# A change to a kernel

A Trainium2 kernel in Tile for eight cores. Each change is traced through the code before it is run; then its result is given, and at the end why.

## The inputs

From the reference program:

~~~python
D_MODEL = 1024
BATCH = 1
SEQ = 256
DEPTH = 2
N_MIXERS = 2
MIX_WIDTH = 2 * D_MODEL
EPS = 1e-6
MEM_LEN = 256
MEM_HEADS = 4
MEM_WIDTH = MIX_WIDTH // 4
MEM_HEAD_DIM = MEM_WIDTH // MEM_HEADS
SSD_HEAD_DIM = 64
SSD_INNER = MIX_WIDTH - MEM_WIDTH
SSD_HEADS = SSD_INNER // SSD_HEAD_DIM
SSD_GROUPS = 4
SSD_HEADS_PER_GROUP = SSD_HEADS // SSD_GROUPS
SSD_STATE = 128
SSD_CONV = 4
SSD_CHUNK = 128
SSD_CONV_DIM = SSD_INNER + 2 * SSD_GROUPS * SSD_STATE
SSD_IN = SSD_INNER + SSD_CONV_DIM + SSD_HEADS + MEM_WIDTH
SB_HEAD_DIM = 128
SB_WIDTH = MIX_WIDTH - MEM_WIDTH
SB_HEADS = SB_WIDTH // SB_HEAD_DIM
SB_BLOCK = 128
SB_IN = 3 * SB_WIDTH + MEM_WIDTH
FFN_HIDDEN = ((-(-8 * D_MODEL // 3) + 255) // 256) * 256
N_SSD_LAYERS = (DEPTH + 1) // 2
N_SB_LAYERS = DEPTH // 2
kernel_name = "hybrid_ssd_stickbreak_memxattn_trunk"
~~~

The reference program's inputs, by name, type and shape, before any split over the cores:

~~~text
x: bfloat16 [1, 256, 1024]
mem: bfloat16 [1, 256, 1024]
mix_norm_g: bfloat16 [2, 1024]
ffn_norm_g: bfloat16 [2, 1024]
mem_norm_g: bfloat16 [1024]
mem_w_kv: bfloat16 [2, 1024, 1024]
mem_q_norm_g: bfloat16 [2, 128]
mem_k_norm_g: bfloat16 [2, 128]
ssd_w_in: bfloat16 [1, 1024, 4632]
ssd_conv_w: bfloat16 [1, 4, 2560]
ssd_conv_b: bfloat16 [1, 2560]
ssd_dt_bias: bfloat16 [1, 24]
ssd_a_log: bfloat16 [1, 24]
ssd_d: bfloat16 [1, 24]
ssd_norm_g: bfloat16 [1, 1536]
ssd_w_out: bfloat16 [1, 2048, 1024]
sb_w_in: bfloat16 [1, 1024, 5120]
sb_q_norm_g: bfloat16 [1, 128]
sb_k_norm_g: bfloat16 [1, 128]
sb_w_out: bfloat16 [1, 2048, 1024]
ffn_w_gate_up: bfloat16 [2, 1024, 5632]
ffn_w_down: bfloat16 [2, 2816, 1024]
~~~

## The kernel

This version passes the check below.

~~~python
from concourse import mybir
import concourse.bass as bass
AF = mybir.ActivationFunctionType
ALU = mybir.AluOpType
AX = mybir.AxisListType
BF = mybir.dt.bfloat16
FH = mybir.dt.float16
F32 = mybir.dt.float32
I32 = mybir.dt.int32
GROUP = [list(range(8))]
EPS = 1e-6
NEG = -1.0e30
YS = 2.0**-4
SS = 2.0**-4
SET_LN = "natural_log_exp_and_others"
SET_TANH = "exp_and_others"
SET_SILU = "silu_and_others"
def input_shard_spec():
    return {}
def kernel(tc, ins, outs):
    nc = tc.nc
    with tc.sbuf_pool(name="w", bufs=1) as wp, tc.sbuf_pool(name="act", bufs=1) as ap, tc.psum_pool(
        name="ps", bufs=8
    ) as pp:
        rx = {}
        for n in ("m0", "m1", "f00", "f01", "s0", "s1", "f10", "f11"):
            rx[n] = ap.tile([128, 1024], FH, name="rx_" + n)
        for b in range(2):
            rx[f"y{b}"] = ap.tile([128, 1026], FH, name=f"rx_y{b}")
        for n in ("F0", "S", "F1"):
            for b in range(2):
                rx[f"{n}{b}"] = ap.tile([128, 8, 128], FH, name=f"rx_{n}{b}")
        for b in range(2):
            rx[f"o{b}"] = ap.tile([128, 1024], BF, name=f"rx_o{b}")
        with tc.collective(replica_groups=GROUP, shared_outs=[t[:] for t in rx.values()], sems=len(rx)) as cc:
            sems = dict(zip(rx, cc.sems))
            def a2a(name, msg):
                dst, src = rx[name][:], msg[:]
                if name[0] == "y":
                    dst, src = dst.bitcast(I32), src.bitcast(I32)
                inc = cc.remote_dma_broadcast_einops(dst, src, remote_sem=sems[name], rearrange="R (S i) f -> S (R i) f")
                cc.wait_inc(sems[name], inc, acquire=[rx[name][:]])
            def gather(name, src, pattern):
                inc = cc.remote_dma_broadcast_einops(rx[name][:], src, remote_sem=sems[name], repeat=pattern)
                cc.wait_inc(sems[name], inc, acquire=[rx[name][:]])
            with tc.manual_schedule():
                body(tc, nc, ins, outs[0], wp, ap, pp, rx, a2a, gather)
def run(*gens):
    live = list(gens)
    while live:
        for g in list(live):
            if next(g, "end") == "end":
                live.remove(g)
def body(tc, nc, ins, out, wp, ap, pp, rx, a2a, gather):
    mm = nc.tensor.matmul
    tp = nc.tensor.transpose
    sp = nc.sync
    gp = nc.gpsimd
    aq = nc.scalar
    act = nc.scalar.activation
    vec = nc.vector
    isq = 128.0**-0.5
    def bank(name, dt=F32):
        return pp.tile([128, 512 if dt == F32 else 1024], dt, name=name, tag="bank")
    def sb(name, shape, dt=FH, tag=None, bufs=1):
        if tag:
            return ap.tile(shape, dt, name=name, tag=tag, bufs=bufs)
        return ap.tile(shape, dt, name=name)
    def wt(name, shape, dt=BF):
        return wp.tile(shape, dt, name=name)
    nc.scalar.preload_act_table_set(SET_LN)
    x_tok = sb("x_tok", [128, 2, 1024], BF, tag="xt")
    for b in range(2):
        sp.dma_start(out=x_tok[:, b, :], in_=ins["x"][0][128 * b : 128 * b + 128, :])
    mem_tok = sb("mem_tok", [128, 2, 1024], BF)
    for b in range(2):
        sp.dma_start(out=mem_tok[:, b, :], in_=ins["mem"][0][128 * b : 128 * b + 128, :])
    vr = [wt(f"vr{i}", [n, 128]) for i, n in enumerate((16, 16, 8))]
    aq.dma_start(out=vr[0][:], in_=ins["mix_norm_g"].rearrange("l (k p) -> (l k) p", p=128))
    aq.dma_start(out=vr[2][:], in_=ins["mem_norm_g"].rearrange("(k p) -> k p", p=128))
    hd_rows = wt("hd_rows", [8, 128])
    aq.dma_start(out=hd_rows[0:2, :], in_=ins["mem_q_norm_g"][:, :])
    aq.dma_start(out=hd_rows[2:4, :], in_=ins["mem_k_norm_g"][:, :])
    aq.dma_start(out=hd_rows[4:5, :], in_=ins["sb_q_norm_g"][:, :])
    aq.dma_start(out=hd_rows[5:6, :], in_=ins["sb_k_norm_g"][:, :])
    pid = sp.partition_id()
    par = pid % 2
    jj = pid // 2
    j64 = sp.snap(jj * 128)
    queue = []
    def load(dst, src, depth=0):
        i = sp.dma_start(out=dst, in_=src)
        if depth:
            tc.add_manual_dep(i.ins, queue[-depth].ins.name, mybir.DependencyInfo(mybir.DependencyClass.Sync, mybir.DependencyReason.DATA), reason="few loads in flight beside the exchanges")
        queue.append(i)
    def cols(t, lo, src, width, c0, depth=0, parts=1):
        sv = src[:, bass.ds(c0, width)].rearrange("(k p) c -> p k c", p=128)
        n = 8 // parts
        for i in range(parts):
            load(t[:, i * n : i * n + n, lo : lo + width], sv[:, i * n : i * n + n, :], depth)
    w_in = ins["ssd_w_in"][0]
    XS0, B0, C0, DT0, QM0 = 1536, 3072, 3584, 4096, 4120
    wA = wt("wA", [128, 8, 768])
    wdt = wt("wdt", [128, 8, 3])
    wkv = [(wt(f"wk{l}", [128, 8, 128]), wt(f"wv{l}", [128, 8, 64])) for l in range(2)]
    wo0 = wt("wo0", [128, 2, 1024])
    so = ins["ssd_w_out"][0]
    def kv_load(l, depth=0):
        cols(wkv[l][0], 0, ins["mem_w_kv"][l], 128, j64, depth)
        cols(wkv[l][1], 0, ins["mem_w_kv"][l], 64, 64 * pid + 512, depth)
    cols(wdt, 0, w_in, 3, DT0 + 3 * pid)
    cols(wA, 0, w_in, 192, XS0 + 192 * pid)
    cols(wA, 192, w_in, 64, 192 * pid + 128)
    cw_x = wt("cw_x", [5, 192])
    cw_b = wt("cw_b", [5, 128])
    cw_c = wt("cw_c", [5, 128])
    for t, c0, n in ((cw_x, 192 * pid, 192), (cw_b, j64 + 1536, 128), (cw_c, j64 + 2048, 128)):
        sp.dma_start(out=t[0:4, :], in_=ins["ssd_conv_w"][0][:, bass.ds(c0, n)])
    kv_load(0)
    cols(wA, 640, w_in, 128, QM0 + j64)
    cols(wA, 384, w_in, 128, B0 + j64)
    cols(wA, 512, w_in, 128, C0 + j64)
    cols(wA, 256, w_in, 128, 192 * pid)
    load(wo0[0:64, 1, :], so[bass.ds(64 * pid + 1536, 64), :])
    load(wo0[:, 0, :], so[bass.ds(192 * pid, 128), :])
    load(wo0[64:128, 1, :], so[bass.ds(192 * pid + 128, 64), :])
    wgu = [wt(f"wgu{l}", [128, 8, 704]) for l in range(2)]
    wdn = [wt(f"wdn{l}", [128, 3, 1024]) for l in range(2)]
    def ffn_load(l, depth):
        for h in range(2):
            cols(wgu[l], 352 * h, ins["ffn_w_gate_up"][l], 352, 352 * pid + 2816 * h, depth, 2)
        s = ins["ffn_w_down"][l]
        load(wdn[l][:, 0, :], s[bass.ds(352 * pid, 128), :], depth)
        load(wdn[l][:, 1, :], s[bass.ds(352 * pid + 128, 128), :], depth)
        load(wdn[l][0:96, 2, :], s[bass.ds(352 * pid + 256, 96), :], depth)
    ffn_load(0, 4)
    kv_load(1, 4)
    sbw = ins["sb_w_in"][0]
    full = sp.snap(192 * pid + 64 * par)
    shar = sp.snap(384 * jj + 64 * par + 128)
    shar_h = sp.snap(384 * jj + 128)
    wS = wt("wS", [128, 8, 640])
    wV = wt("wV", [128, 8, 192])
    wo1 = wt("wo1", [128, 2, 1024])
    cols(wS, 0, sbw, 128, full, 4)
    cols(wS, 128, sbw, 128, shar_h, 4)
    gate_t = wt("gate_t", [1, 2], FH)
    def loads_after(name):
        queue.append(sp.dma_start(out=gate_t[:, 0:1], in_=rx[name][0:1, 0, 0:1]))
    def sb_loads():
        loads_after("F01")
        for lo, width, c0, t in (
            (256, 128, full + 1536, wS),
            (384, 128, shar_h + 1536, wS),
            (512, 128, j64 + 4608, wS),
            (0, 128, full + 3072, wV),
            (128, 64, shar + 3072, wV),
        ):
            cols(t, lo, sbw, width, c0)
        s = ins["sb_w_out"][0]
        load(wo1[:, 0, :], s[bass.ds(full, 128), :])
        load(wo1[64:128, 1, :], s[bass.ds(shar, 64), :])
        load(wo1[0:64, 1, :], s[bass.ds(64 * pid + 1536, 64), :])
    ident = wt("ident", [128, 128])
    ones = wt("ones", [128, 256])
    eps_t = wt("eps_t", [128, 1], F32)
    halves = wt("halves", [1, 256])
    mhalf = wt("mhalf", [128, 2], F32)
    upper = wt("upper", [128, 128])
    lower = wt("lower", [128, 128])
    identh = wt("identh", [128, 128], FH)
    nlower = wt("nlower", [128, 128])
    nones = wt("nones", [128, 128])
    zero_t = wt("zero_t", [128, 128])
    negm = wt("negm", [128, 128])
    identf = wt("identf", [128, 128], F32)
    pairf = wt("pairf", [128, 128], F32)
    pr = wt("pr", [128, 4, 16], F32)
    eye16 = wt("eye16", [128, 16], FH)
    e16f = wt("e16f", [128, 16], F32)
    vec.memset(ident[:], 0.0)
    vec.memset(ones[:], 1.0)
    vec.memset(eps_t[:], EPS)
    vec.memset(halves[:], 0.5)
    vec.memset(mhalf[:], -0.5)
    vec.memset(nones[:], -1.0)
    vec.memset(zero_t[:], 0.0)
    gp.affine_select(out=ident[:], in_=ident[:], compare_op=ALU.not_equal, fill=1.0, base=0, pattern=[[-1, 128]], channel_multiplier=1)
    vec.tensor_copy(identh[:], ident[:])
    vec.tensor_copy(identf[:], ident[:])
    vec.tensor_reduce(out=e16f[:], in_=identf[:].rearrange("p (r i) -> p i r", r=8), axis=AX.X, op=ALU.add)
    vec.tensor_copy(eye16[:], e16f[:])
    vec.tensor_reduce(out=pr[:], in_=identf[:].rearrange("p (q r i) -> p q i r", q=4, r=2), axis=AX.X, op=ALU.add)
    vec.tensor_copy(pairf[:].rearrange("p (q r i) -> p q r i", q=4, r=2), pr[:].unsqueeze(2).to_broadcast([128, 4, 2, 16]))
    gpid = gp.partition_id()
    gj = gp.snap((gpid // 2) * 128)
    cb_x = wt("cb_x", [1, 192])
    cb_b = wt("cb_b", [1, 128])
    cb_c = wt("cb_c", [1, 128])
    hsel = wt("hsel", [1, 3, 3])
    ng_rows = wt("ng_rows", [3, 64])
    for i, k in enumerate(("ssd_dt_bias", "ssd_a_log", "ssd_d")):
        gp.dma_start(out=hsel[:, i, :], in_=ins[k][:, bass.ds(3 * gpid, 3)])
    cbs = ((cw_x, cb_x, 192 * gpid, 192), (cw_b, cb_b, gj + 1536, 128), (cw_c, cb_c, gj + 2048, 128))
    for t, tb, c0, n in cbs:
        gp.dma_start(out=tb[:], in_=ins["ssd_conv_b"][:, bass.ds(c0, n)])
    gp.affine_select(out=upper[:], in_=ones[:, 0:128], compare_op=ALU.is_ge, fill=0.0, base=0, pattern=[[1, 128]], channel_multiplier=-1)
    gp.affine_select(out=lower[:], in_=ones[:, 0:128], compare_op=ALU.is_gt, fill=0.0, base=0, pattern=[[-1, 128]], channel_multiplier=1)
    gp.affine_select(out=negm[:], in_=zero_t[:], compare_op=ALU.is_gt, fill=NEG, base=0, pattern=[[1, 128]], channel_multiplier=-1)
    u_t = {}
    for nme in ("x1", "x2", "b", "c"):
        u_t[nme] = sb("u_" + nme, [128, 260])
        gp.memset(u_t[nme][:, 0:4], 0.0)
    gp.dma_start(out=ng_rows[:], in_=ins["ssd_norm_g"][:, bass.ds(192 * gpid, 192)].rearrange("o (h p) -> (o h) p", p=64))
    gp.dma_start(out=vr[1][:], in_=ins["ffn_norm_g"].rearrange("l (k p) -> (l k) p", p=128))
    x_own = sb("x_own", [16, 2, 1024], BF, tag="xt")
    for b in range(2):
        gp.dma_start(out=x_own[:, b, :], in_=ins["x"][0][bass.ds(16 * gpid + 128 * b, 16), :])
    def fill(n):
        if n:
            p = bank(f"fill{tc_count()}")
            for _ in range(n):
                mm(p[:, 0:256], lhsT=ones[:, 0:128], rhs=ones[:, 0:256], start=True, stop=True)
    cnt = [0]
    def tc_count():
        cnt[0] += 1
        return cnt[0]
    def rstd(out_ap, src, scale, tmp):
        act(tmp, src, AF.Ln, scale=scale, bias=eps_t[:])
        act(out_ap, tmp, AF.Exp, scale=-0.5)
    def rstd_pool(src, n, scale, name):
        t = sb(name, [128, n], F32)
        vec.tensor_scalar(out=t[:], in0=src, scalar1=scale, scalar2=EPS, op0=ALU.mult, op1=ALU.add)
        r = sb(name + "_r", [128, n], F32)
        gp.tensor_tensor(out=r[:], in0=t[:], in1=mhalf[:, 0:n], op=ALU.pow)
        return r
    gT = wt("gT", [128, 40], F32)
    def gains(i, c0, n):
        vT = bank(f"vT{i}", BF)
        tp(vT[:, 0:n], vr[i][:], ident[0:n, 0:n])
        vec.tensor_copy(gT[:, c0 : c0 + n], vT[:, 0:n])
    def squares(src, name, on_act):
        ss = sb(name + "ss", [128, 2], F32)
        for b in range(2):
            scr = sb(f"{name}scr{b}", [128, 1024], BF, tag="scr", bufs=2)
            if on_act[b]:
                act(scr[:], src[:, b, :], AF.Square, accum_out=ss[:, b : b + 1])
            else:
                vec.scalar_tensor_tensor(out=scr[:], in0=src[:, b, :], scalar=1.0, in1=src[:, b, :], op0=ALU.mult, op1=ALU.mult, accum_out=ss[:, b : b + 1])
        return ss
    def normed(src, ss, name):
        hn = sb(name + "_hn", [128, 2, 1024], FH, tag="hn", bufs=1)
        rs = sb(name + "rs", [128, 4], F32)
        for b in range(2):
            rstd(rs[:, b : b + 1], ss[:, b : b + 1], 1.0 / 1024, rs[:, 2 + b : 3 + b])
        for b in range(2):
            vec.tensor_scalar_mul(hn[:, b, :], src[:, b, :], rs[:, b : b + 1])
        return hn
    def turn(hn, name):
        pts = [bank(name + f"_pt{b}", FH) for b in range(2)]
        for b in range(2):
            for k in range(8):
                tp(pts[b][:, k * 128 : (k + 1) * 128], hn[:, b, k * 128 : (k + 1) * 128], identh[:])
        return pts
    def scaled(pts, gbase, name):
        hT = sb(name + "_hT", [128, 8, 256])
        for b in range(2):
            vec.tensor_tensor(
                out=hT[:, :, b * 128 : (b + 1) * 128],
                in0=pts[b][:].rearrange("p (k t) -> p k t", k=8),
                in1=gT[:, gbase : gbase + 8].unsqueeze(2).to_broadcast([128, 8, 128]),
                op=ALU.mult,
            )
        return hT
    fill(16)
    xss = squares(x_tok, "x", (True, False))
    gains(0, 0, 16)
    fill(8)
    xn = normed(x_tok, xss, "x")
    mss = squares(mem_tok, "m", (True, True))
    pts = turn(xn, "x")
    fill(6)
    hT = scaled(pts, 0, "x")
    gains(2, 32, 8)
    def proj(ps_ap, w, lo, n, rhs_fn):
        for k in range(8):
            mm(ps_ap, lhsT=w[:, k, lo : lo + n], rhs=rhs_fn(k), start=(k == 0), stop=(k == 7))
    hrhs = lambda k: hT[:, k, :]
    dg = {}
    cwT = wt("cwT", [128, 16])
    pc = bank("pc", BF)
    def taps():
        for i, (t, lo, n) in enumerate(((cw_x, 0, 128), (cw_x, 128, 64), (cw_b, 0, 128), (cw_c, 0, 128))):
            tp(pc[0:n, 4 * i : 4 * i + 4], t[0:4, lo : lo + n], ident[0:4, 0:4])
        for lo, hi, n in ((0, 4, 128), (4, 8, 64), (8, 16, 128)):
            vec.tensor_scalar_mul(cwT[0:n, lo:hi], pc[0:n, lo:hi], 0.5)
    def diag(i, nme, n, eng):
        d = wt("dg_" + nme, [128, 4, 128])
        eng.tensor_tensor(
            out=d[0:n, :, 0:n],
            in0=ident[0:n, 0:n].unsqueeze(1).to_broadcast([n, 4, n]),
            in1=cwT[0:n, 4 * i : 4 * i + 4].unsqueeze(2).to_broadcast([n, 4, n]),
            op=ALU.mult,
        )
        dg[nme] = d
    pdt = bank("pdt")
    mm(pdt[:, 16:25], lhsT=ones[0:1, 0:128], rhs=hsel[:].rearrange("o a b -> o (a b)"), start=True, stop=True)
    for b in range(2):
        for k in range(8):
            mm(pdt[:, 3 * b : 3 * b + 3], lhsT=hT[:, k, b * 128 : b * 128 + 128], rhs=wdt[:, k, :], start=(k == 0), stop=(k == 7))
    hb = wt("hb", [128, 9], F32)
    vec.tensor_copy(hb[:], pdt[:, 16:25])
    dtr = sb("dtr", [128, 2, 3], F32)
    vec.tensor_tensor(out=dtr[:], in0=pdt[:, 0:6].rearrange("p (b h) -> p b h", b=2), in1=hb[:, 0:3].unsqueeze(1).to_broadcast([128, 2, 3]), op=ALU.add)
    mn = normed(mem_tok, mss, "m")
    dta = sb("dta", [128, 2, 3], F32)
    ea = wt("ea", [128, 3], F32)
    act(dta[:], dtr[:], AF.Abs)
    act(dta[:], dta[:], AF.Exp, scale=-1.0)
    act(ea[:], hb[:, 3:6], AF.Exp)
    act(dta[:], dta[:], AF.Ln, bias=1.0)
    nc.scalar.preload_act_table_set(SET_TANH)
    taps()
    diag(0, "x1", 128, gp)
    diag(1, "x2", 64, gp)
    fill(2)
    px1 = bank("p_x1")
    proj(px1[:, 0:256], wA, 0, 128, hrhs)
    nc.scalar.copy(u_t["x1"][:, 4:260], px1[:, 0:256])
    pts = turn(mn, "m")
    px2 = bank("p_x2")
    proj(px2[:, 0:256], wA, 128, 128, hrhs)
    nc.scalar.copy(u_t["x2"][0:64, 4:260], px2[0:64, 0:256])
    dt = sb("dt", [128, 2, 3], F32)
    vec.scalar_tensor_tensor(out=dt[:], in0=dtr[:], scalar=0.0, in1=dta[:], op0=ALU.max, op1=ALU.add)
    da = sb("da", [128, 2, 3], F32)
    vec.scalar_tensor_tensor(out=da[:], in0=dt[:], scalar=-1.0, in1=ea[:].unsqueeze(1).to_broadcast([128, 2, 3]), op0=ALU.mult, op1=ALU.mult)
    vec.tensor_scalar_max(da[:], da[:], -60000.0)
    mnT = scaled(pts, 32, "m")
    def silu(out_ap, ps_ap, name, view, scale):
        ev = view(sb(name, [128, 256], F32, tag="esilu", bufs=3))
        act(ev, ps_ap, AF.Tanh, scale=scale)
        vec.scalar_tensor_tensor(out=out_ap, in0=ev, scalar=1.0, in1=ps_ap, op0=ALU.add, op1=ALU.mult)
    diag(2, "b", 128, gp)
    diag(3, "c", 128, gp)
    xs = sb("xs", [128, 2, 192])
    xdt = sb("xdt", [128, 2, 3, 64])
    sz1 = sb("sz1", [128, 256])
    sz2 = sb("sz2", [128, 256])
    ez2 = sb("ez2", [128, 256], F32, tag="esilu", bufs=3)
    act(ez2[64:128, :], px2[64:128, 0:256], AF.Tanh, scale=0.5)
    def conv_x(b):
        p = bank(f"pcx{b}")
        for nme, lo, n in (("x1", 0, 128), ("x2", 128, 64)):
            for k in range(4):
                o = 1 + k + b * 128
                mm(p[:, lo : lo + n], lhsT=u_t[nme][0:n, o : o + 128], rhs=dg[nme][0:n, k, 0:n], start=(k == 0), stop=False)
            mm(p[:, lo : lo + n], lhsT=halves[:, 0:128], rhs=cb_x[:, lo : lo + n], start=False, stop=True)
        silu(xs[:, b, :], p[:, 0:192], f"e_x{b}", lambda e: e[:, 0:192], 1.0)
    conv_x(0)
    conv_x(1)
    Rm = sb("Rm", [128, 2, 3, 128])
    for b in range(2):
        for h in range(3):
            vec.tensor_scalar_mul(Rm[:, b, h, :], upper[:], da[:, b, h : h + 1])
    vec.scalar_tensor_tensor(out=sz2[64:128, :], in0=ez2[64:128, :], scalar=1.0, in1=px2[64:128, 0:256], op0=ALU.add, op1=ALU.mult)
    E1, E2 = [], None
    def decay(b):
        pseg = bank(f"pseg{b}")
        mm(pseg[:, 0:384], lhsT=lower[:], rhs=Rm[:, b].rearrange("p h l -> p (h l)"), start=True, stop=True)
        e = sb(f"E1_{b}", [128, 3, 128])
        act(e[:], pseg[:, 0:384].rearrange("p (h l) -> p h l", h=3), AF.Exp)
        E1.append(e)
    hg = wt("hg", [128, 4], F32)
    memkv = {}
    def mem_kv(l):
        wk, wv = wkv[l]
        ksc = sb(f"ksc{l}", [128, 128], BF, tag="ksc")
        kss = sb(f"kss{l}", [128, 2], F32)
        v = sb(f"vm{l}", [128, 2, 64])
        ksb = sb(f"ksb{l}", [128, 2, 128])
        ps = [bank(f"pkv{l}{b}") for b in range(2)]
        for b in range(2):
            for k in range(8):
                mm(ps[b][:, 0:128], lhsT=mnT[:, k, b * 128 : b * 128 + 128], rhs=wk[:, k, :], start=(k == 0), stop=(k == 7))
            for k in range(8):
                mm(ps[b][:, 128:192], lhsT=mnT[:, k, b * 128 : b * 128 + 128], rhs=wv[:, k, :], start=(k == 0), stop=(k == 7))
            act(ksc[:], ps[b][:, 0:128], AF.Square, accum_out=kss[:, b : b + 1])
            nc.scalar.copy(v[:, b, :], ps[b][:, 128:192])
        kr = rstd_pool(kss[:], 2, 1.0 / 128, f"kr{l}")
        yield
        for b in range(2):
            vec.tensor_scalar_mul(ksb[:, b, :], ps[b][:, 0:128], kr[:, b : b + 1])
        pkt = bank(f"pkt{l}", FH)
        for b in range(2):
            tp(pkt[:, b * 128 : b * 128 + 128], ksb[:, b, :], identh[:])
        kn = sb(f"kn{l}", [128, 256])
        vec.tensor_scalar_mul(kn[:], pkt[:, 0:256], hg[:, l : l + 1])
        memkv[l] = (kn, v)
        yield
    mq = {}
    def mem_q(l, b, w, lo, rhs_fn, ln_set):
        n = f"{l}{b}"
        pq = bank("pq" + n)
        proj(pq[:, 0:128], w, lo, 128, rhs_fn)
        qT = sb("mqT" + n, [128, 128])
        vec.tensor_copy(qT[:], pq[:, 0:128])
        qsq = sb("mqs" + n, [128, 128], BF)
        act(qsq[:], pq[:, 0:128], AF.Square)
        yield
        mm(pq[:, 256:257], lhsT=qsq[:], rhs=ones[:, 0:1], start=True, stop=True)
        if ln_set:
            rq = sb("rq" + n, [128, 2], F32)
            rstd(rq[:, 0:1], pq[:, 256:257], 1.0 / 128, rq[:, 1:2])
        else:
            rq = rstd_pool(pq[:, 256:257], 1, 1.0 / 128, "rq" + n)
        mq[n] = (qT, rq)
        yield
    def mem_attn(l, b, out_ap):
        kn, v = memkv[l]
        n = f"{l}{b}"
        qT, rq = mq[n]
        psc = bank("psc" + n)
        mm(psc[:, 0:256], lhsT=qT[:], rhs=kn[:], start=True, stop=True)
        mx = sb("mx" + n, [128, 2], F32)
        vec.tensor_reduce(out=mx[:, 0:1], in_=psc[:, 0:256], axis=AX.X, op=ALU.max)
        vec.scalar_tensor_tensor(out=mx[:, 1:2], in0=mx[:, 0:1], scalar=-1.0, in1=rq[:, 0:1], op0=ALU.mult, op1=ALU.mult)
        yield
        pe = sb("pe" + n, [128, 256])
        sm = sb("sm" + n, [128, 2], F32)
        act(pe[:], psc[:, 0:256], AF.Exp, scale=rq[:, 0:1], bias=mx[:, 1:2], accum_out=sm[:, 0:1])
        yield
        vec.reciprocal(sm[:, 1:2], sm[:, 0:1])
        vec.tensor_scalar_mul(pe[:], pe[:], sm[:, 1:2])
        yield
        pT = bank("pT" + n, FH)
        for m in range(2):
            tp(pT[:, m * 128 : m * 128 + 128], pe[:, m * 128 : m * 128 + 128], identh[:])
        pTs = sb("pTs" + n, [128, 2, 128])
        vec.tensor_copy(pTs[:].rearrange("p a b -> p (a b)"), pT[:, 0:256])
        yield
        po = bank("po" + n)
        for m in range(2):
            mm(po[0:64, 0:128], lhsT=v[:, m, :], rhs=pTs[:, m, :], start=(m == 0), stop=(m == 1))
        nc.scalar.copy(out_ap, po[0:64, 0:128])
        yield
    bcT = {}
    def conv_bc(nme, cb, lo):
        p = bank("p_" + nme)
        proj(p[:, 0:256], wA, lo, 128, hrhs)
        nc.scalar.copy(u_t[nme][:, 4:260], p[:, 0:256])
        yield
        for k in range(4):
            mm(p[:, 256:512], lhsT=dg[nme][:, k, :], rhs=u_t[nme][:, 1 + k : 257 + k], start=(k == 0), stop=False)
        mm(p[:, 256:512], lhsT=cb[:], rhs=halves[:], start=False, stop=True)
        t = sb(nme + "T", [128, 256])
        silu(t[:], p[:, 256:512], "e_" + nme, lambda e: e[:, 0:256], 1.0)
        bcT[nme] = t
        yield
    yg = sb("yg", [128, 2, 256])
    ngT = wt("ngT", [128, 2], F32)
    kvg = mem_kv(0)
    qg = [mem_q(0, b, wA, 640, lambda k, b=b: hT[:, k, b * 128 : b * 128 + 128], False) for b in range(2)]
    next(kvg)
    decay(0)
    decay(1)
    pcs = bank("pcs")
    mm(pcs[:, 0:384], lhsT=ones[:, 0:128], rhs=Rm[:, 1].rearrange("p h l -> p (h l)"), start=True, stop=True)
    E2 = sb("E2", [128, 3, 128])
    act(E2[:], pcs[:, 0:384].rearrange("p (h l) -> p h l", h=3), AF.Exp)
    next(qg[0])
    next(qg[1])
    ph = bank("ph", BF)
    tp(ph[:, 0:6], hd_rows[0:6, :], ident[0:6, 0:6])
    hq = wt("hq", [128, 6], F32)
    vec.tensor_copy(hq[:], ph[:, 0:6])
    for l in range(2):
        vec.scalar_tensor_tensor(out=hg[:, l : l + 1], in0=hq[:, l : l + 1], scalar=isq, in1=hq[:, 2 + l : 3 + l], op0=ALU.mult, op1=ALU.mult)
    vec.tensor_scalar_mul(hg[:, 2:3], hq[:, 4:5], isq)
    vec.tensor_copy(hg[:, 3:4], hq[:, 5:6])
    dI = wt("dI", [128, 3, 128])
    for h in range(3):
        vec.tensor_scalar(out=dI[:, h, :], in0=ident[:], scalar1=hb[:, 6 + h : 7 + h], scalar2=SS, op0=ALU.mult, op1=ALU.mult)
    cb_g = conv_bc("b", cb_b, 384)
    next(cb_g)
    cc_g = conv_bc("c", cb_c, 512)
    next(cc_g)
    next(kvg)
    next(qg[0])
    next(qg[1])
    for b in range(2):
        gp.tensor_tensor(out=xdt[:, b], in0=xs[:, b, :].rearrange("p (h d) -> p h d", h=3), in1=dt[:, b, :].unsqueeze(2).to_broadcast([128, 3, 64]), op=ALU.mult)
    next(cb_g)
    ma = [mem_attn(0, b, yg[0:64, 1, 128 * b : 128 * b + 128]) for b in range(2)]
    next(ma[0])
    next(ma[1])
    pz1 = bank("p_z1")
    proj(pz1[:, 0:256], wA, 256, 128, hrhs)
    next(ma[0])
    next(ma[1])
    next(ma[0])
    next(ma[1])
    next(cc_g)
    silu(sz1[:], pz1[:, 0:256], "e_z1", lambda e: e[:, 0:256], 0.5)
    bT, cT = bcT["b"], bcT["c"]
    st = sb("st", [128, 192])
    pbt = bank("pbt", FH)
    tp(pbt[:, 0:128], bT[:, 0:128], identh[:])
    btok = sb("btok", [128, 128])
    nc.scalar.copy(btok[:], pbt[:, 0:128])
    xdec = sb("xdec", [128, 3, 64])
    gp.tensor_tensor(out=xdec[:], in0=xdt[:, 0], in1=E1[0][:, :, 127:128].to_broadcast([128, 3, 64]), op=ALU.mult)
    nc.scalar.preload_act_table_set(SET_LN)
    Ws = []
    def scan_w(b):
        sl = slice(b * 128, b * 128 + 128)
        pG = bank(f"pG{b}")
        mm(pG[:, 0:128], lhsT=bT[:, sl], rhs=cT[:, sl], start=True, stop=True)
        Gm = sb(f"Gm{b}", [128, 128])
        vec.scalar_tensor_tensor(out=Gm[:], in0=pG[:, 0:128], scalar=SS, in1=upper[:], op0=ALU.mult, op1=ALU.mult)
        W = sb(f"W{b}", [128, 3, 128])
        vec.tensor_tensor(out=W[:], in0=E1[b][:], in1=Gm[:].unsqueeze(1).to_broadcast([128, 3, 128]), op=ALU.mult)
        Ws.append(W)
    scan_w(0)
    pst = bank("pst")
    mm(pst[:, 0:192], lhsT=btok[:], rhs=xdec[:].rearrange("p h d -> p (h d)"), start=True, stop=True)
    scan_w(1)
    vec.tensor_scalar_mul(st[:], pst[:, 0:192], SS)
    CE = sb("CE", [128, 3, 128])
    gp.tensor_tensor(out=CE[:], in0=E2[:], in1=cT[:, 128:256].unsqueeze(1).to_broadcast([128, 3, 128]), op=ALU.mult)
    next(ma[0])
    next(ma[1])
    png = bank("png")
    mm(png[0:64, 0:1], lhsT=ng_rows[:], rhs=ident[0:3, 0:1], start=True, stop=True)
    mm(png[64:128, 0:1], lhsT=ng_rows[:], rhs=ident[0:3, 1:2], start=True, stop=True)
    mm(png[64:128, 1:2], lhsT=ng_rows[:], rhs=ident[0:3, 2:3], start=True, stop=True)
    next(ma[0])
    next(ma[1])
    vec.tensor_scalar_mul(ngT[:, 0:1], png[:, 0:1], 0.5 * YS)
    vec.tensor_scalar_mul(ngT[64:128, 1:2], png[64:128, 1:2], 0.5 * YS)
    def ssd_y(b):
        py = bank(f"py{b}")
        for h in range(3):
            pt = (py[0:64, 0:128], py[64:128, 0:128], py[64:128, 128:256])[h]
            mm(pt, lhsT=xdt[:, b, h, :], rhs=Ws[b][:, h, :], start=True, stop=False)
            mm(pt, lhsT=xs[:, b, 64 * h : 64 * h + 64], rhs=dI[:, h, :], start=False, stop=(b == 0))
            if b == 1:
                mm(pt, lhsT=st[:, 64 * h : 64 * h + 64], rhs=CE[:, h, :], start=False, stop=True)
        return py
    ysq = {}
    def ssd_gate(b, py):
        sl = slice(b * 128, b * 128 + 128)
        yz = sb(f"yz{b}", [128, 256], F32)
        vec.tensor_mul(yz[:, 0:128], py[:, 0:128], sz1[:, sl])
        vec.tensor_mul(yz[64:128, 128:256], py[64:128, 128:256], sz2[64:128, sl])
        vec.tensor_scalar_mul(yg[:, 0, sl], yz[:, 0:128], ngT[:, 0:1])
        vec.tensor_scalar_mul(yg[64:128, 1, sl], yz[64:128, 128:256], ngT[64:128, 1:2])
        sq = sb(f"ysq{b}", [128, 256], BF)
        act(sq[:, 0:128], yz[:, 0:128], AF.Square)
        act(sq[64:128, 128:256], yz[64:128, 128:256], AF.Square)
        ysq[b] = sq
    def out_proj(name, terms, n=1024, mid=None):
        msg = sb("msg_" + name, [128, n], FH, tag="msg", bufs=3)
        ps = [bank(f"pop_{name}{hf}") for hf in range(2)]
        last = len(terms) - 1
        head = terms[:-1] if last else terms
        for hf in range(2):
            for i, (l, rf) in enumerate(head):
                mm(ps[hf][:], lhsT=l, rhs=rf(hf), start=(i == 0), stop=(last == 0))
        if mid:
            mid()
        if last:
            l, rf = terms[-1]
            for hf in range(2):
                mm(ps[hf][:], lhsT=l, rhs=rf(hf), start=False, stop=True)
        nc.scalar.copy(msg[:, 0:512], ps[0][:])
        vec.tensor_copy(msg[:, 512:1024], ps[1][:])
        return msg
    def send_m(b):
        sl = slice(b * 128, b * 128 + 128)
        a2a(f"m{b}", out_proj(f"m{b}", [(yg[0:64, 1, sl], lambda hf: wo0[0:64, 1, hf * 512 : hf * 512 + 512])]))
    def send_y(b):
        sl = slice(b * 128, b * 128 + 128)
        pss = bank(f"pss{b}")
        mm(pss[:, 0:1], lhsT=ysq[b][:, 0:128], rhs=ones[:, 0:1], start=True, stop=False)
        mm(pss[:, 0:1], lhsT=ysq[b][64:128, 128:256], rhs=ones[64:128, 0:1], start=False, stop=True)
        msg = out_proj(
            f"y{b}",
            [
                (yg[:, 0, sl], lambda hf: wo0[:, 0, hf * 512 : hf * 512 + 512]),
                (yg[64:128, 1, sl], lambda hf: wo0[64:128, 1, hf * 512 : hf * 512 + 512]),
            ],
            n=1026,
        )
        vec.tensor_copy(msg[:, 1024:1026].bitcast(F32), pss[:, 0:1])
        a2a(f"y{b}", msg)
    pys = [ssd_y(b) for b in range(2)]
    ssd_gate(0, pys[0])
    send_m(0)
    ssd_gate(1, pys[1])
    send_y(0)
    send_m(1)
    send_y(1)
    def hview(name, b):
        return rx[f"{name}{b}"][:].rearrange("p r (i k) -> p k (r i)", k=8)
    xres = {}
    def norm_gather(name, b, acc, gbase):
        av = acc[:, 0:128].rearrange("p (k i) -> p k i", k=8)
        n = f"{name}{b}"
        sq = sb("sq" + n, [128, 128], BF, tag="nsq", bufs=2)
        act(sq[:], acc[:, 0:128], AF.Square)
        xg = sb("xg" + n, [128, 8, 16], F32, tag="nxg", bufs=2)
        vec.tensor_tensor(out=xg[:], in0=av, in1=gT[:, gbase : gbase + 8].unsqueeze(2).to_broadcast([128, 8, 16]), op=ALU.mult)
        x = sb("x" + n, [128, 128], F32)
        vec.tensor_copy(x[:], acc[:, 0:128])
        xres[n] = x
        yield
        pn = bank("pn" + n)
        for k in range(8):
            mm(pn[:, 0:16], lhsT=ones[:, 0:128], rhs=sq[:, k * 16 : k * 16 + 16], start=(k == 0), stop=(k == 7))
        rs = sb("rs" + n, [128, 2, 16], F32, tag="nrs", bufs=2)
        rstd(rs[:, 0, :], pn[:, 0:16], 1.0 / 1024, rs[:, 1, :])
        ho = sb("ho" + n, [128, 128], FH, tag="nho", bufs=2)
        vec.tensor_tensor(out=ho[:].rearrange("p (i k) -> p k i", k=8), in0=xg[:], in1=rs[:, 0, :].unsqueeze(1).to_broadcast([128, 8, 16]), op=ALU.mult)
        gather(n, ho[:], "R p f -> S p R f")
        yield
    def reduce_norm(name, b, src, xprev, gbase):
        acc = bank(f"acc{name}{b}")
        mm(acc[:, 0:128], lhsT=identf[:], rhs=xprev[:], start=True, stop=False)
        for k in range(8):
            mm(acc[:, k * 16 : k * 16 + 16], lhsT=rx[src][:, k * 128 : k * 128 + 128], rhs=eye16[:], start=False, stop=(k == 7))
        yield from norm_gather(name, b, acc, gbase)
    def ffn_up(l, b):
        hv = hview(f"F{l}", b)
        hid = sb(f"hid{l}{b}", [128, 3, 128], FH, tag="hid", bufs=2)
        pa = bank(f"pga{l}{b}")
        for i, lo in enumerate((0, 128, 352, 480)):
            for k in range(8):
                mm(pa[:, i * 128 : i * 128 + 128], lhsT=wgu[l][:, k, lo : lo + 128], rhs=hv[:, k], start=(k == 0), stop=(k == 7))
        ea_ = sb(f"fe{l}{b}", [128, 512], F32, tag="f2k", bufs=2)
        act(ea_[:, 0:256], pa[:, 0:256], AF.Silu)
        vec.tensor_mul(hid[:, 0:2, :].rearrange("p a t -> p (a t)"), ea_[:, 0:256], pa[:, 256:512])
        yield
        pb = bank(f"pgb{l}{b}")
        for i, lo in enumerate((256, 608)):
            for k in range(8):
                mm(pb[0:96, i * 128 : i * 128 + 128], lhsT=wgu[l][:, k, lo : lo + 96], rhs=hv[:, k], start=(k == 0), stop=(k == 7))
        act(ea_[0:96, 256:384], pb[0:96, 0:128], AF.Silu)
        vec.tensor_mul(hid[0:96, 2, :], ea_[0:96, 256:384], pb[0:96, 128:256])
        yield
        terms = [
            (hid[0:n, m, :], lambda hf, m=m, n=n: wdn[l][0:n, m, hf * 512 : hf * 512 + 512]) for m, n in ((0, 128), (1, 128), (2, 96))
        ]
        a2a(f"f{l}{b}", out_proj(f"f{l}{b}", terms))
        yield
    gains(1, 16, 16)
    vec.tensor_scalar_mul(nlower[:], lower[:], -1.0)
    kv1 = mem_kv(1)
    next(kv1)
    def reduce0(b):
        acc = bank(f"acc0{b}")
        for k in range(8):
            ks, ko = slice(k * 128, k * 128 + 128), slice(k * 16, k * 16 + 16)
            mm(acc[:, ko], lhsT=x_own[:, b, ks], rhs=ident[0:16, 0:16], start=(k == 0), stop=False)
        for k in range(8):
            ks, ko = slice(k * 128, k * 128 + 128), slice(k * 16, k * 16 + 16)
            mm(acc[:, ko], lhsT=rx[f"m{b}"][:, ks], rhs=eye16[:], start=False, stop=False)
        yield
        pgs = bank(f"pgs{b}")
        mm(pgs[:, 0:1], lhsT=pairf[:], rhs=rx[f"y{b}"][:, 1024:1026].bitcast(F32), start=True, stop=True)
        grs = sb(f"grs{b}", [128, 2], F32)
        rstd(grs[:, 0:1], pgs[:, 0:1], 0.25 / 384 / SS**2, grs[:, 1:2])
        selg = sb(f"selg{b}", [128, 16])
        vec.tensor_scalar(out=selg[:], in0=eye16[:], scalar1=grs[:, 0:1], scalar2=1.0 / (YS * SS), op0=ALU.mult, op1=ALU.mult)
        yield
        for k in range(8):
            ks, ko = slice(k * 128, k * 128 + 128), slice(k * 16, k * 16 + 16)
            mm(acc[:, ko], lhsT=rx[f"y{b}"][:, ks], rhs=selg[:], start=False, stop=(k == 7))
        yield from norm_gather("F0", b, acc, 16)
    run(reduce0(0))
    r = reduce0(1)
    next(r)
    fill(6)
    run(r)
    nc.scalar.preload_act_table_set(SET_SILU)
    sb_loads()
    fill(6)
    run(ffn_up(0, 0))
    run(kv1)
    g = ffn_up(0, 1)
    next(g)
    next(g)
    nc.scalar.preload_act_table_set(SET_LN)
    next(g)
    run(reduce_norm("S", 0, "f00", xres["F00"], 8))
    fill(6)
    run(reduce_norm("S", 1, "f01", xres["F01"], 8))
    loads_after("S1")
    ffn_load(1, 0)
    fill(6)
    qk = sb("qk", [128, 4, 2, 128])
    vs = sb("vs", [128, 2, 192])
    og = sb("og", [128, 2, 256])
    def sb_proj(b):
        hv = hview("S", b)
        p = bank(f"pqk{b}")
        for m in range(4):
            proj(p[:, m * 128 : m * 128 + 128], wS, m * 128, 128, lambda k: hv[:, k])
        sq = sb(f"qksq{b}", [128, 512], BF, tag="qksq", bufs=2)
        act(sq[:], p[:], AF.Square)
        mg = mem_q(1, b, wS, 512, lambda k: hv[:, k], True)
        next(mg)
        ps = bank(f"pqks{b}")
        mm(ps[:], lhsT=ones[:, 0:128], rhs=sq[:], start=True, stop=True)
        pv = bank(f"pv{b}")
        for k in range(8):
            mm(pv[:, 0:192], lhsT=hv[:, k], rhs=wV[:, k, :], start=(k == 0), stop=(k == 7))
        yield
        r = sb(f"rqk{b}", [128, 512], F32, tag="f2k", bufs=2)
        rstd(r[:], ps[:], 1.0 / 128, r[:])
        next(mg)
        vec.tensor_copy(vs[:, b, :], pv[:, 0:192])
        yield
        for i in range(2):
            vec.scalar_tensor_tensor(
                out=qk[:, 2 * i : 2 * i + 2, b, :],
                in0=p[:, 256 * i : 256 * i + 256].rearrange("p (a t) -> p a t", a=2),
                scalar=hg[:, 2 + i : 3 + i],
                in1=r[:, 256 * i : 256 * i + 256].rearrange("p (a t) -> p a t", a=2),
                op0=ALU.mult,
                op1=ALU.mult,
            )
        yield
    def sb_attn(b):
        nb = b + 1
        w = 256 * nb
        pz = bank(f"pz{b}")
        for h in range(2):
            for si in range(nb):
                o = (h * nb + si) * 128
                mm(pz[:, o : o + 128], lhsT=qk[:, 2 + h, si, :], rhs=qk[:, h, b, :], start=True, stop=(si < b))
                if si == b:
                    mm(pz[:, o : o + 128], lhsT=ident[:], rhs=negm[:], start=False, stop=True)
        a = sb(f"za{b}", [128, 512], F32, tag="f2k", bufs=2)
        act(a[:, 0:w], pz[:, 0:w], AF.Abs)
        act(a[:, 0:w], a[:, 0:w], AF.Exp, scale=-1.0)
        act(a[:, 0:w], a[:, 0:w], AF.Ln, bias=1.0)
        yield
        spl = sb(f"spl{b}", [128, 512], BF, tag="spl")
        vec.scalar_tensor_tensor(out=spl[:, 0:w], in0=pz[:, 0:w], scalar=0.0, in1=a[:, 0:w], op0=ALU.max, op1=ALU.add)
        lsg = sb(f"lsg{b}", [128, 512], BF, tag="lsg")
        vec.scalar_tensor_tensor(out=lsg[:, 0:w], in0=pz[:, 0:w], scalar=0.0, in1=a[:, 0:w], op0=ALU.min, op1=ALU.subtract)
        yield
        pE = bank(f"pE{b}")
        mm(pE[:, 0:w], lhsT=nlower[:], rhs=spl[:, 0:w], start=True, stop=False)
        if b:
            ev = pE[:].rearrange("p (h s t) -> p h s t", h=2, s=2)
            sv = spl[:].rearrange("p (h s t) -> p h s t", h=2, s=2)
            mm(ev[:, :, 0, :], lhsT=nones[:], rhs=sv[:, :, 1, :], start=False, stop=False)
        mm(pE[:, 0:w], lhsT=ident[:], rhs=lsg[:, 0:w], start=False, stop=True)
        w_ = sb(f"wt{b}", [128, 512], FH, tag="wt")
        act(w_[:, 0:w], pE[:, 0:w], AF.Exp)
        yield
        po = bank(f"po_{b}")
        for h in range(2):
            dst = po[:, 0:128] if h == 0 else po[64:128, 128:256]
            n = 128 if h == 0 else 64
            for si in range(nb):
                o = (h * nb + si) * 128
                mm(dst, lhsT=vs[:, si, 128 * h : 128 * h + n], rhs=w_[:, o : o + 128], start=(si == 0), stop=(si == b))
        sl = slice(b * 128, b * 128 + 128)
        vec.tensor_copy(og[:, 0, sl], po[:, 0:128])
        nc.scalar.copy(og[64:128, 1, sl], po[64:128, 128:256])
        yield
    def sb_out(b):
        sl = slice(b * 128, b * 128 + 128)
        terms = [(og[:, i, sl], lambda hf, i=i: wo1[:, i, hf * 512 : hf * 512 + 512]) for i in range(2)]
        a2a(f"s{b}", out_proj(f"s{b}", terms))
        yield
    mout = [og[0:64, 1, b * 128 : b * 128 + 128] for b in range(2)]
    p0, p1 = sb_proj(0), sb_proj(1)
    s0, s1 = sb_attn(0), sb_attn(1)
    m0, m1 = mem_attn(1, 0, mout[0]), mem_attn(1, 1, mout[1])
    for g in (p0, p0, p0, p1, s0, m0, p1, s0, m0, s0, p1, s1, m0, s0, m0, m1, m0, s1, m1):
        next(g)
    run(sb_out(0))
    for g in (s1, m1, m1, s1, m1):
        next(g)
    run(sb_out(1))
    run(reduce_norm("F1", 0, "s0", xres["S0"], 24))
    run(reduce_norm("F1", 1, "s1", xres["S1"], 24))
    nc.scalar.preload_act_table_set(SET_SILU)
    fill(6)
    run(ffn_up(1, 0))
    run(ffn_up(1, 1))
    for b in range(2):
        x3 = xres[f"F1{b}"]
        xo = sb(f"xo{b}", [16, 1024], BF)
        for hf in range(2):
            p = bank(f"pfin{b}{hf}")
            for k in range(4):
                kk = hf * 4 + k
                mm(p[0:16, k * 128 : k * 128 + 128], lhsT=x3[:, kk * 16 : kk * 16 + 16], rhs=identf[:], start=(k == 0), stop=False)
            mm(p[0:16, :], lhsT=eye16[:], rhs=rx[f"f1{b}"][:, hf * 512 : hf * 512 + 512], start=False, stop=True)
            if hf == 0:
                nc.scalar.copy(xo[:, 0:512], p[0:16, :])
            else:
                vec.tensor_copy(xo[:, 512:1024], p[0:16, :])
        gather(f"o{b}", xo[:], "R i f -> S (R i) f")
        sp.dma_start(out=out[0][128 * b : 128 * b + 128, :], in_=rx[f"o{b}"][:])
~~~

## The check

Each version is built for the chip and then run in the instruction-level simulator with its race detector on. The run must end, and the outputs must be finite and agree with the reference within bounds. A version can fail by a data race, a semaphore race, a deadlock, NaN or inf, wrong values, a read of memory that it has not written, or a refusal by the build. The simulator fills memory that was never written with NaN and refuses most reads of bytes that still belong to an earlier tile. Tile gives a tile its slot at its first write; tiles of one tag take their slots in the order in which the code first writes them, while other ready work may be reordered; a deadlock over slots is found when the kernel is built.

## Change 1, to the kernel above

~~~diff
--- before.py
+++ after.py
@@ -72,7 +72,7 @@
     x_tok = sb("x_tok", [128, 2, 1024], BF, tag="xt")
     for b in range(2):
         sp.dma_start(out=x_tok[:, b, :], in_=ins["x"][0][128 * b : 128 * b + 128, :])
-    mem_tok = sb("mem_tok", [128, 2, 1024], BF)
+    mem_tok = sb("mem_tok", [128, 2, 1024], BF, tag="mt")
     for b in range(2):
         sp.dma_start(out=mem_tok[:, b, :], in_=ins["mem"][0][128 * b : 128 * b + 128, :])
     vr = [wt(f"vr{i}", [n, 128]) for i, n in enumerate((16, 16, 8))]
@@ -100,7 +100,7 @@
             load(t[:, i * n : i * n + n, lo : lo + width], sv[:, i * n : i * n + n, :], depth)
     w_in = ins["ssd_w_in"][0]
     XS0, B0, C0, DT0, QM0 = 1536, 3072, 3584, 4096, 4120
-    wA = wt("wA", [128, 8, 768])
+    wA = wt("wA", [128, 8, 832])
     wdt = wt("wdt", [128, 8, 3])
     wkv = [(wt(f"wk{l}", [128, 8, 128]), wt(f"wv{l}", [128, 8, 64])) for l in range(2)]
     wo0 = wt("wo0", [128, 2, 1024])
@@ -109,18 +109,18 @@
         cols(wkv[l][0], 0, ins["mem_w_kv"][l], 128, j64, depth)
         cols(wkv[l][1], 0, ins["mem_w_kv"][l], 64, 64 * pid + 512, depth)
     cols(wdt, 0, w_in, 3, DT0 + 3 * pid)
-    cols(wA, 0, w_in, 192, XS0 + 192 * pid)
-    cols(wA, 192, w_in, 64, 192 * pid + 128)
+    cols(wA, 0, w_in, 256, 192 * pid + (XS0 - 64))
+    cols(wA, 256, w_in, 64, 192 * pid + 128)
     cw_x = wt("cw_x", [5, 192])
     cw_b = wt("cw_b", [5, 128])
     cw_c = wt("cw_c", [5, 128])
     for t, c0, n in ((cw_x, 192 * pid, 192), (cw_b, j64 + 1536, 128), (cw_c, j64 + 2048, 128)):
         sp.dma_start(out=t[0:4, :], in_=ins["ssd_conv_w"][0][:, bass.ds(c0, n)])
     kv_load(0)
-    cols(wA, 640, w_in, 128, QM0 + j64)
-    cols(wA, 384, w_in, 128, B0 + j64)
-    cols(wA, 512, w_in, 128, C0 + j64)
-    cols(wA, 256, w_in, 128, 192 * pid)
+    cols(wA, 704, w_in, 128, QM0 + j64)
+    cols(wA, 448, w_in, 128, B0 + j64)
+    cols(wA, 576, w_in, 128, C0 + j64)
+    cols(wA, 320, w_in, 128, 192 * pid)
     load(wo0[0:64, 1, :], so[bass.ds(64 * pid + 1536, 64), :])
     load(wo0[:, 0, :], so[bass.ds(192 * pid, 128), :])
     load(wo0[64:128, 1, :], so[bass.ds(192 * pid + 128, 64), :])
@@ -136,31 +136,28 @@
     ffn_load(0, 4)
     kv_load(1, 4)
     sbw = ins["sb_w_in"][0]
-    full = sp.snap(192 * pid + 64 * par)
-    shar = sp.snap(384 * jj + 64 * par + 128)
-    shar_h = sp.snap(384 * jj + 128)
+    hdc = sp.snap(384 * jj + 128 * par)
     wS = wt("wS", [128, 8, 640])
-    wV = wt("wV", [128, 8, 192])
-    wo1 = wt("wo1", [128, 2, 1024])
-    cols(wS, 0, sbw, 128, full, 4)
-    cols(wS, 128, sbw, 128, shar_h, 4)
+    wV = wt("wV", [128, 8, 256])
+    wo1 = wt("wo1", [128, 3, 1024])
+    cols(wS, 0, sbw, 256, hdc, 4)
+    cols(wS, 256, sbw, 256, hdc + 1536, 4)
+    cols(wV, 0, sbw, 256, hdc + 3072, 4)
     gate_t = wt("gate_t", [1, 2], FH)
+    share4 = wt("share4", [128, 4], F32)
+    share = wt("share", [128, 2], F32)
+    vec.memset(share4[:], 1.0)
+    vec.memset(share4[:, 1:3], 0.5)
+    sp.dma_start(out=share[:], in_=share4[:, bass.ds(2 * par, 2)])
     def loads_after(name):
-        queue.append(sp.dma_start(out=gate_t[:, 0:1], in_=rx[name][0:1, 0, 0:1]))
+        queue.append(sp.dma_start(out=gate_t[:, 0:1], in_=rx[name][0:1, 0:1] if name[0] == "f" else rx[name][0:1, 0, 0:1]))
     def sb_loads():
         loads_after("F01")
-        for lo, width, c0, t in (
-            (256, 128, full + 1536, wS),
-            (384, 128, shar_h + 1536, wS),
-            (512, 128, j64 + 4608, wS),
-            (0, 128, full + 3072, wV),
-            (128, 64, shar + 3072, wV),
-        ):
-            cols(t, lo, sbw, width, c0)
+        cols(wS, 512, sbw, 128, j64 + 4608)
         s = ins["sb_w_out"][0]
-        load(wo1[:, 0, :], s[bass.ds(full, 128), :])
-        load(wo1[64:128, 1, :], s[bass.ds(shar, 64), :])
-        load(wo1[0:64, 1, :], s[bass.ds(64 * pid + 1536, 64), :])
+        load(wo1[0:64, 2, :], s[bass.ds(64 * pid + 1536, 64), :])
+        loads_after("f00")
+        load(wo1[:, 0:2, :], s[bass.ds(hdc, 256), :].rearrange("(k p) c -> p k c", p=128))
     ident = wt("ident", [128, 128])
     ones = wt("ones", [128, 256])
     eps_t = wt("eps_t", [128, 1], F32)
@@ -325,11 +322,11 @@
     diag(1, "x2", 64, gp)
     fill(2)
     px1 = bank("p_x1")
-    proj(px1[:, 0:256], wA, 0, 128, hrhs)
+    proj(px1[:, 0:256], wA, 64, 128, hrhs)
     nc.scalar.copy(u_t["x1"][:, 4:260], px1[:, 0:256])
     pts = turn(mn, "m")
     px2 = bank("p_x2")
-    proj(px2[:, 0:256], wA, 128, 128, hrhs)
+    proj(px2[:, 0:256], wA, 192, 128, hrhs)
     nc.scalar.copy(u_t["x2"][0:64, 4:260], px2[0:64, 0:256])
     dt = sb("dt", [128, 2, 3], F32)
     vec.scalar_tensor_tensor(out=dt[:], in0=dtr[:], scalar=0.0, in1=dta[:], op0=ALU.max, op1=ALU.add)
@@ -387,6 +384,8 @@
                 mm(ps[b][:, 128:192], lhsT=mnT[:, k, b * 128 : b * 128 + 128], rhs=wv[:, k, :], start=(k == 0), stop=(k == 7))
             act(ksc[:], ps[b][:, 0:128], AF.Square, accum_out=kss[:, b : b + 1])
             nc.scalar.copy(v[:, b, :], ps[b][:, 128:192])
+            if l == 1 and b == 0:
+                yield
         kr = rstd_pool(kss[:], 2, 1.0 / 128, f"kr{l}")
         yield
         for b in range(2):
@@ -460,7 +459,7 @@
     yg = sb("yg", [128, 2, 256])
     ngT = wt("ngT", [128, 2], F32)
     kvg = mem_kv(0)
-    qg = [mem_q(0, b, wA, 640, lambda k, b=b: hT[:, k, b * 128 : b * 128 + 128], False) for b in range(2)]
+    qg = [mem_q(0, b, wA, 704, lambda k, b=b: hT[:, k, b * 128 : b * 128 + 128], False) for b in range(2)]
     next(kvg)
     decay(0)
     decay(1)
@@ -481,9 +480,9 @@
     dI = wt("dI", [128, 3, 128])
     for h in range(3):
         vec.tensor_scalar(out=dI[:, h, :], in0=ident[:], scalar1=hb[:, 6 + h : 7 + h], scalar2=SS, op0=ALU.mult, op1=ALU.mult)
-    cb_g = conv_bc("b", cb_b, 384)
+    cb_g = conv_bc("b", cb_b, 448)
     next(cb_g)
-    cc_g = conv_bc("c", cb_c, 512)
+    cc_g = conv_bc("c", cb_c, 576)
     next(cc_g)
     next(kvg)
     next(qg[0])
@@ -495,7 +494,7 @@
     next(ma[0])
     next(ma[1])
     pz1 = bank("p_z1")
-    proj(pz1[:, 0:256], wA, 256, 128, hrhs)
+    proj(pz1[:, 0:256], wA, 320, 128, hrhs)
     next(ma[0])
     next(ma[1])
     next(ma[0])
@@ -655,8 +654,6 @@
         yield
     gains(1, 16, 16)
     vec.tensor_scalar_mul(nlower[:], lower[:], -1.0)
-    kv1 = mem_kv(1)
-    next(kv1)
     def reduce0(b):
         acc = bank(f"acc0{b}")
         for k in range(8):
@@ -677,11 +674,18 @@
             ks, ko = slice(k * 128, k * 128 + 128), slice(k * 16, k * 16 + 16)
             mm(acc[:, ko], lhsT=rx[f"y{b}"][:, ks], rhs=selg[:], start=False, stop=(k == 7))
         yield from norm_gather("F0", b, acc, 16)
-    run(reduce0(0))
-    r = reduce0(1)
-    next(r)
-    fill(6)
-    run(r)
+    r0, r1, kv1 = reduce0(0), reduce0(1), mem_kv(1)
+    next(r0)
+    next(r0)
+    next(kv1)
+    next(r0)
+    next(r1)
+    next(r0)
+    next(r1)
+    next(kv1)
+    fill(4)
+    next(r1)
+    run(r1)
     nc.scalar.preload_act_table_set(SET_SILU)
     sb_loads()
     fill(6)
@@ -699,8 +703,8 @@
     ffn_load(1, 0)
     fill(6)
     qk = sb("qk", [128, 4, 2, 128])
-    vs = sb("vs", [128, 2, 192])
-    og = sb("og", [128, 2, 256])
+    vs = sb("vs", [128, 2, 256])
+    og = sb("og", [128, 3, 256])
     def sb_proj(b):
         hv = hview("S", b)
         p = bank(f"pqk{b}")
@@ -714,12 +718,12 @@
         mm(ps[:], lhsT=ones[:, 0:128], rhs=sq[:], start=True, stop=True)
         pv = bank(f"pv{b}")
         for k in range(8):
-            mm(pv[:, 0:192], lhsT=hv[:, k], rhs=wV[:, k, :], start=(k == 0), stop=(k == 7))
+            mm(pv[:, 0:256], lhsT=hv[:, k], rhs=wV[:, k, :], start=(k == 0), stop=(k == 7))
         yield
         r = sb(f"rqk{b}", [128, 512], F32, tag="f2k", bufs=2)
         rstd(r[:], ps[:], 1.0 / 128, r[:])
         next(mg)
-        vec.tensor_copy(vs[:, b, :], pv[:, 0:192])
+        vec.tensor_copy(vs[:, b, :], pv[:, 0:256])
         yield
         for i in range(2):
             vec.scalar_tensor_tensor(
@@ -763,21 +767,19 @@
         yield
         po = bank(f"po_{b}")
         for h in range(2):
-            dst = po[:, 0:128] if h == 0 else po[64:128, 128:256]
-            n = 128 if h == 0 else 64
             for si in range(nb):
                 o = (h * nb + si) * 128
-                mm(dst, lhsT=vs[:, si, 128 * h : 128 * h + n], rhs=w_[:, o : o + 128], start=(si == 0), stop=(si == b))
+                mm(po[:, 128 * h : 128 * h + 128], lhsT=vs[:, si, 128 * h : 128 * h + 128], rhs=w_[:, o : o + 128], start=(si == 0), stop=(si == b))
         sl = slice(b * 128, b * 128 + 128)
-        vec.tensor_copy(og[:, 0, sl], po[:, 0:128])
-        nc.scalar.copy(og[64:128, 1, sl], po[64:128, 128:256])
+        vec.tensor_scalar_mul(og[:, 0, sl], po[:, 0:128], share[:, 0:1])
+        act(og[:, 1, sl], po[:, 128:256], AF.Copy, scale=share[:, 1:2])
         yield
     def sb_out(b):
         sl = slice(b * 128, b * 128 + 128)
-        terms = [(og[:, i, sl], lambda hf, i=i: wo1[:, i, hf * 512 : hf * 512 + 512]) for i in range(2)]
+        terms = [(og[0:n, i, sl], lambda hf, i=i, n=n: wo1[0:n, i, hf * 512 : hf * 512 + 512]) for i, n in ((2, 64), (0, 128), (1, 128))]
         a2a(f"s{b}", out_proj(f"s{b}", terms))
         yield
-    mout = [og[0:64, 1, b * 128 : b * 128 + 128] for b in range(2)]
+    mout = [og[0:64, 2, b * 128 : b * 128 + 128] for b in range(2)]
     p0, p1 = sb_proj(0), sb_proj(1)
     s0, s1 = sb_attn(0), sb_attn(1)
     m0, m1 = mem_attn(1, 0, mout[0]), mem_attn(1, 1, mout[1])
@@ -793,9 +795,10 @@
     fill(6)
     run(ffn_up(1, 0))
     run(ffn_up(1, 1))
+    xo2 = sb("xo2", [16, 2, 1024], BF, tag="mt")
     for b in range(2):
         x3 = xres[f"F1{b}"]
-        xo = sb(f"xo{b}", [16, 1024], BF)
+        xo = xo2[:, b, :]
         for hf in range(2):
             p = bank(f"pfin{b}{hf}")
             for k in range(4):
@@ -806,5 +809,5 @@
                 nc.scalar.copy(xo[:, 0:512], p[0:16, :])
             else:
                 vec.tensor_copy(xo[:, 512:1024], p[0:16, :])
-        gather(f"o{b}", xo[:], "R i f -> S (R i) f")
+        gather(f"o{b}", xo, "R i f -> S (R i) f")
         sp.dma_start(out=out[0][128 * b : 128 * b + 128, :], in_=rx[f"o{b}"][:])
~~~

### Trace

1. The diff, in order.
- `mem_tok` joins tag "mt", bufs 1.
- `wA` becomes 832 columns wide, with its loads and offsets moved.
- `full`/`shar`/`shar_h` become `hdc`; `wV`, `wo1`, `vs` and `og` grow; two `wS` loads and the `wV` load move earlier.
- `share4`/`share` are new, with an SBUF-to-SBUF DMA on SP.
- `loads_after` gains a two-dimensional branch for "f" names, and `sb_loads` gains `loads_after("f00")`.
- The `proj`, `mem_q` and `conv_bc` offsets into `wA` change.
- `mem_kv(1)` gets an extra yield and is interleaved with `reduce0`, touching tag "bank".
- `sb_attn` writes full heads scaled by `share`; `sb_out` has three terms.
- `xo2`, tag "mt", replaces two `xo` tiles.

2. `wA` columns. The load `cols(wA, 0, w_in, 256, 192 * pid + (XS0 - 64))` puts source 1472+192·pid at column 0, so x starts at column 64. Core 0 reads 1472..1727, and core 7 reads 2816..3071, inside the matrix. px1 takes 64..191 (x 0..127). px2 takes 192..319: x 128..191, then z 128..191 loaded at 256. pz1 takes 320..447, B 448, C 576, q 704..831. Each consumer uses its new offset. Columns 0..63 are loaded and never read. Closed.

3. Heads. There are 12 heads and `hdc = 384*jj + 128*par`. Core 0 has heads 0 and 1, core 1 has heads 1 and 2, core 7 has heads 10 and 11 (1280..1535). q is at `wS` 0..255, k at 256..511, v in `wV` 0..255, which matches `qk[:, h]`, `qk[:, 2 + h]` and `vs[:, si, 128 * h ...]`. `share4` is 1, .5, .5, 1. The slice at 2·par gives (1, .5) for even cores and (.5, 1) for odd ones, so the common head is counted as two halves. The slice ends at 4 of 4. `wo1[:, 0:2]` holds rows hdc..hdc+255 and `wo1[0:64, 2]` the memory rows; `og[0:64, 2]` meets them. The sum is right.

4. Legality of the scaled copies. `vec.tensor_scalar_mul` reads PSUM with one [128,1] fp32 SBUF scalar. The ACT Copy takes `scale=share[:, 1:2]`, and the Trainium skill's ScalarE page allows scale as a per-partition pointer. The output is SBUF fp16. Nothing illegal shows. `share` is written long before, by a DMA that follows the two memsets through tracked accesses.

5. Space. Growth is wA 1024, wV 1024, wo1 2048, vs 256, og 512, share tiles 24: 4888 bytes per partition. The two `xo` tiles give back 4096, so net +792. Total: rx 36872 (8×2048 + 2×2052 + 6×2048 + 2×2048), pool "w" 91498, pool "act" 81316, together 209686. Rounding the small tiles to 32 bytes adds about 1.1 KiB: near 210.8 KB of about 212,800 bytes (about 208 KiB). It fits by about 2 KiB on that rounding; the builder's exact rounding is not printed.

6. Tag "mt". `mem_tok` is last read by `normed(mem_tok, ...)`; `xo2` is first written after the second FFN. The release precedes the write. `xo2[:, 0, :]` and `xo2[:, 1, :]` are disjoint, so the o0 exchange and the b=1 copies do not touch the same bytes.

7. Banks in the interleaving. First writes run acc00, pgs0, pkv10, acc01, pnF00, pgs1, pkv11, fill, pnF01. Could a slot wait on itself? `pkv10` and `pkv11` stay until `run(kv1)`, that is two of eight; acc00 ends with the first stage of `norm_gather`, pgs0 with its rstd. Six banks rotate, and no release waits on a first write that needs its own slot. Trips: r0 takes four `next` calls to its last yield, with `gather` F00 issued in the fourth; r1 gets three plus `run(r1)`, which issues F01. `xres` is set in both. Closed.

8. Gates. `loads_after("F01")` in `sb_loads` reads `rx["F01"]`; `run(r1)` has already traced `gather("F01")` with its `wait_inc`. The S1 gate likewise follows `reduce_norm("S", 1, ...)`. Who writes `rx["f00"]` before `loads_after("f00")`? Its only writer is `a2a(f"f{l}{b}", out_proj(...))` with l=0, b=0, inside `ffn_up(0, 0)`. The order in the text is

`sb_loads()`
`fill(6)`
`run(ffn_up(0, 0))`

So the gate DMA `in_=rx[name][0:1, 0:1]` is traced before any exchange has been issued for f00. `wait_inc(sems["f00"], ..., acquire=[rx["f00"][:]])` is traced later still, so no dependency makes the DMA wait on the arrival.

9. Could the order come from something else? `queue.append(...)` is done at once, not deferred; `sb_loads` is a plain function, not a generator. The SP DMA has no `depth` dependency. Its destination `gate_t[:, 0:1]` was written by the F01 gate, which holds it only until F01 has landed. On core 0 the SP queue runs: F01 gate, `wS` 512 load, `wo1[0:64, 2]` load, f00 gate. The f00 gate is free right after the F01 gate completes. f00 needs up-projections, Silu, down-projection, evacuation and an exchange on all eight cores. The read therefore comes first, on bytes nothing has written: `rx["f00"]` is a bufs=1 tile with its own name and no earlier writer.

10. The same read against remote writes. Another core sends its f00 block when its own FFN is done; its chain includes this core's F00 but not this core's SP gate DMA. So that write is also unordered with the read, a possible race behind the first fault. The value goes only to `gate_t`, which no compute reads, so it would not spoil the output; the check still fails a read of unwritten memory.

11. The remaining place: `loads_after` indexing. `rx["f00"]` is [128,1024], so the "f" branch's two indices fit; "F01" and "S1" take three. The shape is right; only the call's position is wrong.

12. Ranking. Met first is the f00 gate: a read of `rx["f00"]` traced and executed before its only writer, on every likely schedule. The unordered remote write follows it, and the near-full SBUF is a smaller doubt. The rest, including head sharing and bank order, closes. The forecast is a failure by reading never-written memory, with a race report the nearest alternative.

Verdict before the run: it reads memory that it has not written, or goes out of bounds (chance of passing: 12 in 100).

### Result

The version read memory that it had not written, or went out of bounds.

~~~text
concourse.bass_interp.WorkerFailure: Worker process crashed during simulation: 1 (exit code 1), 2 (exit code 1), 3 (exit code 1), 4 (exit code 1), 5 (exit code 1), 6 (exit code 1), 7 (exit code 1), 8 (exit code 1)
Worker 1 raised RuntimeError: Attempt to read data for sbuf tensor rx_f00_105 (id: 8) accessed memory that's uninitialized
(The other workers' errors are in this exception's `raised`, and on stderr.)
~~~

## Trying a fix

Step 8 of the trace found this fault: Worker 1's uninitialized `rx_f00_105` is the tile read by `loads_after("f00")`. The repair must trace that gate, and the `wo1[:, 0:2]` load behind it, after `run(ffn_up(0, 0))`, whose `a2a` declares the arrival; the intended pacing then stays.

~~~diff
--- before.py
+++ after.py
@@ -157,6 +157,4 @@
         s = ins["sb_w_out"][0]
         load(wo1[0:64, 2, :], s[bass.ds(64 * pid + 1536, 64), :])
-        loads_after("f00")
-        load(wo1[:, 0:2, :], s[bass.ds(hdc, 256), :].rearrange("(k p) c -> p k c", p=128))
     ident = wt("ident", [128, 128])
     ones = wt("ones", [128, 256])
@@ -691,4 +689,6 @@
     fill(6)
     run(ffn_up(0, 0))
+    loads_after("f00")
+    load(wo1[:, 0:2, :], ins["sb_w_out"][0][bass.ds(hdc, 256), :].rearrange("(k p) c -> p k c", p=128))
     run(kv1)
     g = ffn_up(0, 1)
~~~

The gate now follows the `wait_inc` that acquires `rx["f00"]`, so its read waits for the arrival and is also ordered after every remote write. The f00 exchange needs nothing that SP issues behind the gate, and `wo1` is first read in `sb_out(0)`, much later. No tile grows. What could still show is a fault the crash hid: the dynamic `share4` copy, the new bank order, or the nearly full SBUF, though that last was passed by the build. Chance of passing: 87 in 100.

The patched version passed the check.

The run confirms that the new order passes, with no second fault behind the crash; it was not run on a chip. The patch cures the fault: the gate's wait is now real, so the `wo1[:, 0:2, :]` load can no longer begin before f00 has arrived, which is the pacing the change intended. Moving all of `sb_loads()` after `run(ffn_up(0, 0))` would also trace the gate after its `wait_inc`.

## Why change 1 failed

`cc.wait_inc` here merely declares a coming count: of this core's accesses to the `acquire=` buffer, only the later ones wait for it. This rule is settled from the tools' source. Before the change the gates named only F01 and S1, and each was traced after its own `gather`, so each had a count to wait for.

On a chip the early read would fetch stale bytes into `gate_t`, which no compute reads. The gate would cease to delay the `wo1` load, whose data would still be right. By the code, the harm is lost pacing and not a wrong output; not run on a chip.

The trace in hindsight. The forecast was right. Steps 8 and 9 decided it, from the call order and the sole writer of `rx["f00"]`.

Step 5's net growth holds: `mem_tok` already occupied 4096 bytes, and `xo2` needs 2·1024·2 = 4096 in the same slot, so dropping the two 2048-byte tiles gives 4888 − 4096 = 792. Its "rx 36872" holds too: 8·2048 + 2·2052 + 6·2048 + 2·2048 = 36864 + 8 = 36872. Its pool sums stand there without terms; counted from the code without rounding, pool "w" is 91498 as stated, but "act" without rx is 81308, so 81316 and the total 209686 are eight bytes high, which changes nothing. The crash of change 1 came in the simulation, after the build, so the build had already found space and no deadlock over the banks of step 7; the patched version adds that the bank order also passes the run.

Step 10's possible race is removed in the patched version, where the gate follows `wait_inc`.

To carry over. When a dummy read of an exchange buffer serves as a gate for loads, check that the call that traces the read stands after the call that issues the exchange and its `wait_inc`, since only later accesses wait.
